# A change to a kernel

A Trainium2 kernel in raw Bass. Each change is traced through the code before it is run; then its result is given, and at the end why.

## The inputs

From the reference program:

~~~python
D_MODEL = 2048
BATCH = 1
SEQ = 256
DEPTH = 2
DEC_BATCH = 8
DEC_SEQ = 1
PAST_LEN = 2048
PAGE_SIZE = 128
N_A_LAYERS = DEPTH // 2
N_B_LAYERS = DEPTH - N_A_LAYERS
RMS_EPS = 1e-6
D_POOL = D_MODEL
POOL_WINDOWS = (2, 4, 8, 16)
N_POOL_GROUPS = len(POOL_WINDOWS)
POOL_GROUP_DIM = D_POOL // N_POOL_GROUPS
POOL_STATE = max(POOL_WINDOWS) - 1
HEAD_DIM = 128
DIL_PATTERNS = ((128, 1), (512, 4), (2048, 16))
N_DIL_GROUPS = len(DIL_PATTERNS)
HEADS_PER_GROUP = D_MODEL // 256
N_KV_HEADS = HEADS_PER_GROUP // 2
KV_DIM = N_KV_HEADS * HEAD_DIM
DIL_BLOCK = 128
MAX_WINDOW = max(w for w, _ in DIL_PATTERNS)
N_MEM = 256
MEM_HEADS = 4
MEM_HEAD_DIM = 128
MEM_DIM = MEM_HEADS * MEM_HEAD_DIM
D_FF = -(-8 * D_MODEL // (3 * 256)) * 256
kernel_name = 'yoco_pool_dilated_mem_decoder_step'
~~~

The reference program's inputs, by name, type and shape:

~~~text
x_prompt: float32 [1, 256, 2048]
x_sample: float32 [8, 1, 2048]
mem_prompt: float32 [1, 256, 2048]
state_pool: float32 [1, 8, 15, 2048]
cache_win_k: float32 [8, 2048, 4, 128]
cache_win_v: float32 [8, 2048, 4, 128]
cache_mem_k: float32 [2, 8, 256, 4, 128]
cache_mem_v: float32 [2, 8, 256, 4, 128]
norm_mix: float32 [2, 2048]
norm_mem_q: float32 [2, 2048]
norm_mem_kv: float32 [2, 2048]
norm_ffn: float32 [2, 2048]
pool_w_in: float32 [1, 2048, 2048]
pool_w_group: float32 [1, 4, 512, 512]
pool_scale: float32 [1, 2048]
pool_w_out: float32 [1, 2048, 2048]
norm_kv: float32 [2048]
w_k_shared: float32 [2048, 512]
w_v_shared: float32 [2048, 512]
dil_w_q: float32 [1, 2048, 3072]
dil_w_o: float32 [1, 1024, 2048]
mem_w_q: float32 [2, 2048, 512]
mem_w_k: float32 [2, 2048, 512]
mem_w_v: float32 [2, 2048, 512]
mem_w_o: float32 [2, 512, 2048]
ffn_w_gate: float32 [2, 2048, 5632]
ffn_w_up: float32 [2, 2048, 5632]
ffn_w_down: float32 [2, 5632, 2048]
norm_final: float32 [2048]
~~~

## The kernel

This version passes the check below. Parts that the changes do not touch are left out, as marked.

~~~python
from contextlib import ExitStack
import numpy as np
import concourse.bass as bass
from concourse import mybir
F32 = mybir.dt.float32
F32R = mybir.dt.float32r
ALU = mybir.AluOpType
ACT = mybir.ActivationFunctionType
AX = mybir.AxisListType
P = 128
D = 2048
DC = D // P
TP = 256
TS = 8
T = TP + TS
# ... lines 16 to 19 left out
KVH = 4
NG = 3
NH = 8
DILS = (1, 4, 16)
PAST = 2048
WIN_KEYS = 128
NST = 15
# ... lines 27 to 29 left out
BLK = 2048
NSPLIT = 4
PARTS = (16, 16, 12)
GAIN = {"memkv": (0, 16), "mix": (32, 48), "memq": (64, 80), "ffn": (96, 112), "kv": (128,), "final": (144,),
# ... lines 34 to 48 left out
N0, G0 = {}, {}
_n = _g = 0
for _name, _nb, _ni in PHASES:
    N0[_name], G0[_name] = _n, _g
    _n += _nb
    _g += _ni
NBLOCKS = _n
TURN0, _t = {}, 0
for _name, _nb, _ni in PHASES:
# ... lines 58 to 64 stand in the diff
    if _l == 0:
        CACHED += [(("dk", b), (b - 1) % 5 if b else 6) for b in range(TS)]
        CACHED += [(("dv", b), (b + 7) % 5) for b in range(TS)]
CACHED_SLOT = dict(CACHED)
CACHED_LAND, _c = {}, [0] * 9
for _k, _s in CACHED:
# ... lines 71 to 77 stand in the diff
STORED = [16, 16, 48, 48, 64, 64]
GAINS_IN = 16 * 7
STAT = {"mem": 1, "mix0": 2, "memq0": 3, "ffn0": 4, "kv": 5, "memq1": 6, "ffn1": 7, "final": 8}
def trunk(nc, a, o):
    (y_p, y_s, pool_p, pool_s, wk_p, wv_p, k_s, v_s, mem_k_p, mem_v_p) = o
    ctx = ExitStack()
    with ctx:
        def sb(name, shape, dt=F32):
            return ctx.enter_context(nc.sbuf_tensor(name, shape, dt))
        def sem(name):
            return ctx.enter_context(nc.semaphore(name))
        raw = sb("raw", [P, 2, BLK])
# ... lines 90 to 92 left out
        with nc.sbuf_tensor("xs", [P, DC, 2, T], F32R) as xs:
            pass
        xs_flat = sb("xs_flat", [P, DC * 2 * T])
        with nc.sbuf_tensor("hA", [P, 8, 2, T], F32R) as hA:
            pass
        hA_flat = sb("hA_flat", [P, 8 * 2 * T])
        with nc.sbuf_tensor("hB", [P, 8, 2, T], F32R) as hB:
            pass
        att = sb("att", [P, 16 * T])
        mKT = sb("mKT", [P, 2, NH_MEM, TP])
        mV = sb("mV", [P, 2, 2, MEMD])
        KT = sb("KT", [P, KVH, T])
        V = sb("V", [P, 2, MEMD])
        mask = sb("mask", [P, NG, 2 * P])
        ident = sb("ident", [P, P])
        ones = sb("ones", [P, P])
        gains = sb("gains", [P, 176])
        R = sb("R", [P, T])
        Rc = sb("Rc", [P, 3])
        ssq = sb("ssq", [P, 2, T])
        eps = sb("eps", [P, 1])
        small = sb("small", [P, 32])
        tmp = sb("tmp", [P, 2360])
# ... lines 116 to 131 left out
        stage = att[:, 0:1024]
        stage2 = att[:, 1024:2048]
        stage_m = tmp[:, 0:1024]
        stage_u = KT[:, :, :].rearrange("p h t -> p (h t)")[:, 0:1024]
# ... lines 136 to 138 left out
        S = tmp[:, 0:1152]
# ... lines 140 to 150 left out
        std = sb("std", [P, T])
        stdc = sb("stdc", [P, 3])
        sq = sb("sq", [P, 2, T])
        acc = ctx.enter_context(nc.psum_tensor("acc", [P, 4, 512], F32))
        ab = ctx.enter_context(nc.psum_tensor("ab", [P, 4, 512], F32))
        ident_in, gains_in, mask_in = sem("ident_in"), sem("gains_in"), sem("mask_in")
        raw_in = [sem("raw_in0"), sem("raw_in1")]
        hi_ready, lo_ready = sem("hi_ready"), sem("lo_ready")
# ... lines 159 to 164 stand in the diff
        silu_ready = sem("silu_ready")
        zeros_ready = sem("zeros_ready")
        s_ready, s_free = sem("s_ready"), sem("s_free")
        nb_ready, e_ready, p_ready = sem("nb_ready"), sem("e_ready"), sem("p_ready")
        t_ready, pt_ready = sem("t_ready"), sem("pt_ready")
        o_ready, os_ready = sem("o_ready"), sem("os_ready")
        scored = sem("scored")
# ... lines 172 to 177 stand in the diff
        vrep_in = sem("vrep_in")
        def counter():
            seen = {}
# ... lines 181 to 190 left out
        def weight_source(n):
# ... lines 192 to 211 left out
            if name == "dq":
                hp, g = divmod(i // 2, NG)
# ... lines 214 to 216 left out
            layer, kind, part = int(name[1]), name[2], int(name[3])
# ... lines 218 to 224 left out
        def raw_as(slot, nk):
            return raw[:, slot, :].rearrange("p (k c) -> p k c", k=nk)
        def cached(key, j=0):
# ... lines 228 to 233 stand in the diff
                return hA_flat[:, 8 * T:8 * T + BLK] if s == 5 else xs_flat[:, s * BLK:(s + 1) * BLK]
            if s == 6:
                return (mKT[:, 0, 0:2, :], mKT[:, 0, 2:4, :])[j].rearrange("p h t -> p (h t)") if j < 2 else mV[:, 0, 0, :]
            return xs_flat[:, (3 * s + j) * MEMD:(3 * s + j + 1) * MEMD]
        def load_cached(eng, key):
            kind, i = key
            done = cached_in[CACHED_SLOT[key]]
            if kind == "mem":
                eng.dma_start(cached(key), a["mem_prompt"][0, i * P:(i + 1) * P, :]).then_inc(done, 16)
            elif kind == "x" and i < 2:
                eng.dma_start(cached(key), a["x_prompt"][0, i * P:(i + 1) * P, :]).then_inc(done, 16)
            elif kind == "x":
                eng.dma_start(cached(key)[0:TS, :], a["x_sample"][:, 0, :]).then_inc(done, 16)
            elif kind == "state":
                eng.dma_start(cached(key)[0:TS * NST, :], a["state_pool"][0].rearrange("b t c -> (b t) c")).then_inc(done, 16)
            elif kind[0] == "m":
                src = a["cache_mem_k" if kind[1] == "k" else "cache_mem_v"][int(kind[2]), 2 * i:2 * i + 2]
                eng.dma_start(cached(key).rearrange("p (b k c) -> p b k c", b=2, k=2),
                              src.rearrange("b (k p) h d -> p b k (h d)", p=P)).then_inc(done, 16)
            else:
                src = a["cache_win_k" if kind == "dk" else "cache_win_v"][i].rearrange("t h d -> t (h d)")
                for g, d in enumerate(DILS):
                    rows = src[PAST - WIN_KEYS * d:PAST, :].rearrange("(p q) c -> p q c", q=d)[:, 0, :]
                    eng.dma_start(cached(key, g), rows).then_inc(done, 16)
        def cached_landed(eng, key):
# ... lines 259 to 264 stand in the diff
            def load_block(n):
                if n >= 2:
                    eng.wait_ge(hi_ready, n - 1)
                    eng.wait_ge(lo_ready, n - 1)
                src = weight_source(n)
                eng.dma_start(raw_as(n % 2, src.shape[1]), src).then_inc(raw_in[n % 2], 16)
            def loop_blocks(name, turns, per, source):
                with eng.Fori(0, turns) as i:
                    for j in range(per):
# ... lines 274 to 276 left out
                        src = source(i, j)
                        eng.dma_start(raw_as(n % 2, src.shape[1]), src).then_inc(raw_in[n % 2], 16)
# ... lines 279 to 281 left out
            for l in range(2):
                for part in range(3):
# ... lines 284 to 289 stand in the diff
                if name in in_loop and n == N0[name]:
                    turns, per = in_loop[name]
                    l, part = int(name[1]), int(name[3])
                    f0 = sum(PARTS[:part])
# ... lines 294 to 298 left out
                            a["ffn_w_down"][l], f0 + 8 * (j % 2), 8, i * 512 + 256 * (j // 2)))
                    n += turns * per
# ... lines 301 to 306 stand in the diff
            following = counter()
            def hi(n, more=0):
# ... lines 309 to 311 left out
                nc.scalar.activation(whi[:, n % NSPLIT, :], raw[:, n % 2, :], ACT.Copy).then_inc(hi_ready, 1)
            def upto(n):
                while at[0] <= min(n, NBLOCKS - 1):
                    hi(at[0])
# ... lines 316 to 322 stand in the diff
                    last = nc.scalar.activation(stdc[0:TS, 2:3], ab[0:TS, 3, 302:303], ACT.Sqrt, bias=eps[0:TS, :],
                                                scale=1.0 / D)
                last.then_inc(std_ready, 1)
# ... lines 326 to 331 left out
            def copy_item(g, out, in_):
                eng.wait_ge(acc_free, g)
                nc.scalar.copy(out, in_).then_inc(acc_free, 1)
# ... lines 335 to 363 left out
            def ffn(l):
                for part in range(3):
# ... lines 366 to 381 left out
                    if part < 2:
                        nd = N0[f"f{l}d{part}"]
                        with eng.Fori(0, 4) as i:
                            for j in range(4):
                                hi(nd + 2 + j, 4 * i)
# ... lines 387 to 399 stand in the diff
            upto(N0["grp"] + 1)
            for gi in range(4):
                upto(N0["grp"] + gi + 2)
                for j in range(2):
# ... lines 404 to 406 left out
                    eng.wait_ge(acc_free, g)
# ... lines 408 to 410 left out
                    last.then_inc(acc_free, 1)
# ... lines 412 to 447 left out
            for b in range(5, TS):
                dil_keys(b)
            dil_samples_exp(1)
            upto(N0["mq1"] + 2)
            root(STAT["memq1"])
# ... lines 453 to 459 stand in the diff
            following = counter()
            def block_ready(n, more=0):
                eng.wait_ge(hi_ready, more + (n + 1))
                eng.wait_ge(lo_ready, more + (n + 1))
            def item_free(g, more=0):
                if g >= 2:
                    eng.wait_ge(acc_free, more + (g - 1))
# ... lines 467 to 474 left out
            def htile(k, width=T):
                h, k = (hA, k) if k < 8 else (hB, k - 8)
                return h[:, k, 0, 0:width], h[:, k, 1, 0:width]
            def xs_wait(gen):
                return lambda k: eng.wait_ge(xs_ready, 16 * GEN[gen] + k + 1)
# ... lines 480 to 495 left out
            def pair_phase(name, items, nb, tile, ready=None, width=T, after_first=None):
                for j in range(items):
                    pair_item(N0[name] + nb * j, G0[name] + j, nb, tile, ready if j == 0 else None, width=width,
                              after_first=after_first if j == 0 else None)
# ... lines 500 to 517 left out
            def value_phase(name, samples, tile=None):
# ... lines 519 to 522 left out
                for i in range(4):
                    block_ready(n + i)
                    s = (n + i) % NSPLIT
                    for c in range(3 if samples else 2):
                        out, t0, tn = (acc[:, 2 * (g % 2) + c, :], c * P, P) if c < 2 else (acc[0:TS, 2 * ((g + 1) % 2), :], TP, TS)
# ... lines 528 to 535 left out
            def turn_item(g, parts):
                item_free(g)
                for rows, j, n, src in parts:
                    last = nc.tensor.transpose(acc[0:rows, 2 * (g % 2) + j // 4, (j % 4) * P:(j % 4) * P + n],
                                               src, ident[0:src.shape[0], 0:src.shape[0]])
# ... lines 541 to 547 stand in the diff
                    for m in range(2):
                        last = mm(ab[0:tn, 3, 300 + c:301 + c], ssq[:, m, c * P:c * P + tn], ones[:, 0:1],
                                  start=m == 0, stop=m == 1)
                last.then_inc(stat_ready, 1)
            def mem_attention(l):
# ... lines 553 to 555 left out
                def scores(h):
                    eng.wait_ge(acc_free, g + h // 2 + 1)
# ... lines 558 to 563 left out
                def turn_probabilities(h):
                    following(eng, p_ready)
                    for k in range(2):
                        for q in range(2):
                            last = nc.tensor.transpose(ab[:, 2, k * TP + q * P:k * TP + (q + 1) * P],
                                                       Pm[:, h % 2, q, k * P:(k + 1) * P], ident[:, :])
                    last.then_inc(t_ready, 1)
                def weigh(h):
                    following(eng, pt_ready)
                    if h:
                        eng.wait_ge(h_ready, h0 + h)
                    for k in range(2):
                        last = mm(ab[:, 3, 0:TP], mV[:, l, k, h * P:(h + 1) * P], PTm[:, k, :], start=k == 0, stop=k == 1)
                    last.then_inc(o_ready, 1)
                def turn_keys(b):
                    key = (f"mk{l}", b // 2)
                    cached_landed(eng, key)
                    rows = cached(key).rearrange("p (b k c) -> p b k c", b=2, k=2)
# ... lines 582 to 597 left out
                def sample_values(b):
# ... lines 599 to 602 left out
                    key = (f"mv{l}", b // 2)
                    cached_landed(eng, key)
                    rows = cached(key).rearrange("p (b k c) -> p b k c", b=2, k=2)
                    r = 32 * (b % 4)
                    for k in range(2):
                        for h in range(NH_MEM):
                            last = mm(ab[r:r + NH_MEM, (3, 0)[b // 4], 0:P], PTzM[:, k, b, h, :],
                                      rows[:, b % 2, k, h * P:(h + 1) * P], start=k == h == 0, stop=k == 1 and h == NH_MEM - 1)
                    last.then_inc(v_used, 1)
                def turn_outputs(q):
                    following(eng, os_ready)
# ... lines 614 to 628 stand in the diff
                sample_scores(1)
                weigh(2)
                turn_probabilities(3)
                sample_scores(2)
                weigh(3)
# ... lines 634 to 655 left out
            def dil_scores(h):
                a_, hh, kv = (h // 2) % 2, h % 2, h // 2
                eng.wait_ge(acc_free, G0["dq"] + 3 * (h // 2) + 3)
                if h:
                    eng.wait_ge(s_free, h)
                for g in range(NG):
                    mm(ab[:, g // 2, (g % 2) * TP:(g % 2 + 1) * TP], qd[:, a_, g, hh, P:TP], KT[:, kv, 0:TP],
                       start=True, stop=True)
                for g in range(NG):
                    last = mm(ab[:, 2, g * P:(g + 1) * P], qd[:, a_, g, hh, 0:P], KT[:, kv, 0:P], start=True, stop=True)
                last.then_inc(s_ready, 1)
            def dil_turn(h):
                following(eng, p_ready)
                if h:
                    eng.wait_ge(h_ready, hd + h)
                for j, c in enumerate((TP, 0, P)):
                    last = nc.tensor.transpose(ab[:, 3, j * P:(j + 1) * P], Pn[:, c:c + P], ident[:, :])
                last.then_inc(t_ready, 1)
            def dil_out(h):
                following(eng, pt_ready)
                v = slice((h // 2) * P, (h // 2 + 1) * P)
                mm(ab[:, 3, 0:TP], V[:, 0, v], PT[:, 0:TP], start=True, stop=False)
                mm(ab[:, 3, P:TP], V[:, 1, v], PT[:, TP:TP + P], start=False, stop=True).then_inc(o_ready, 1)
            gk = G0["dk"]
            def dil_turn_keys(b):
                cached_landed(eng, ("dk", b))
                for part in range(2):
                    turn_item(gk + 2 * b + part, [(P, i, P, cached(("dk", b), j // 4)[:, (j % 4) * P:(j % 4 + 1) * P])
                                                  for i, j in enumerate(range(6 * part, 6 * part + 6))])
            def dil_sample_scores(b):
                eng.wait_ge(acc_free, gk + 2 * b + 2)
                if b == 0:
                    eng.wait_ge(s_free, NH)
                r = 32 * (b % 4)
                for g in range(NG):
                    for kv in range(KVH):
                        last = mm(ab[r:r + NH, b // 4, g * 129:(g + 1) * 129], QzD[:, g, b, kv, :],
                                  KTb[:, b % 2, KVH * g + kv, :], start=g == kv == 0,
                                  stop=kv == KVH - 1, skip_group_check=True)
                last.then_inc(scored, 1)
# ... lines 696 to 700 left out
            def dil_sample_values(b):
# ... lines 702 to 707 left out
                for g in range(NG):
                    for kv in range(KVH):
                        last = mm(ab[r:r + NH, (3, 0)[b // 4], 0:P], PTzD[:, g, b, kv, :],
                                  cached(("dv", b), g)[:, kv * P:(kv + 1) * P], start=g == kv == 0,
                                  stop=g == NG - 1 and kv == KVH - 1)
                last.then_inc(v_used, 1)
            def dil_turn_outputs(q):
                following(eng, os_ready)
                nc.tensor.transpose(ab[:, 1 + q, 0:P], Os[:, q, :], ident[:, :]).then_inc(t_ready, 1)
# ... lines 717 to 731 stand in the diff
                dil_turn_keys(6)
                dil_turn_samples(0)
                dil_sample_scores(5)
                dil_turn_keys(7)
                dil_sample_scores(6)
# ... lines 737 to 757 left out
            pair_item(N0["memk0"], G0["memk0"], 2, xtile, xs_wait("memkv0"), width=TP)
            pair_item(N0["memk0"] + 2, G0["memk0"] + 1, 2, xtile, width=TP, after_first=lambda: statistics(STAT["mem"], TP, 2))
            def memory_keys_out(l):
                eng.wait_ge(acc_free, G0[f"memk{l}"] + 2)
                turn_item(G0[f"memkt{l}"], [(P, 4 * c + h, P, mKT[:, l, h, c * P:(c + 1) * P])
# ... lines 763 to 769 stand in the diff
                if c < 2:
                    for j in range(2):
                        turn_item(G0["xt"] + 2 * c + j, [(P, m, P, rows[:, (8 * j + m) * P:(8 * j + m + 1) * P])
                                                         for m in range(8)])
                else:
# ... lines 775 to 778 left out
                    last.then_inc(turned, 1)
# ... lines 780 to 791 left out
            def ffn(l):
                for part in range(3):
# ... lines 794 to 806 left out
                    else:
                        for q in range(4):
                            quad_item(N0[d_] + 3 * q, G0[d_] + 2 * q, 3, htile, h_wait(base) if q == 0 else None)
            def mem_layer(l):
                mem_attention(l)
                eng.wait_ge(h_ready, H0[f"m{l}"] + 5)
                for i in range(4):
                    quad_item(N0[f"mo{l}"] + i, G0[f"mo{l}"] + 2 * i, 1, htile, None)
                ffn(l)
            mem_layer(0)
            pair_phase("ksh", 2, 2, xtile, xs_wait("kv"), after_first=lambda: statistics(STAT["kv"], T, 3))
            value_phase("vsh", True)
# ... lines 819 to 847 stand in the diff
            at = [0]
            following = counter()
            def lo(n, more=0):
# ... lines 851 to 854 left out
                v.tensor_tensor(wlo[:, n % NSPLIT, :], raw[:, n % 2, :], whi[:, n % NSPLIT, :].bitcast(F32),
                                ALU.subtract).then_inc(lo_ready, 1)
            def upto(n):
                while at[0] <= min(n, NBLOCKS - 1):
                    lo(at[0])
                    at[0] += 1
            def block_used(n, more=0, half=2):
                eng.wait_ge(half_used, more * 2 + (2 * n + half))
            def banks(g, width=T):
                return acc[:, 2 * (g % 2):2 * (g % 2) + 2, 0:width]
            def columns(g):
                return acc[:, 2 * (g % 2):2 * (g % 2) + 2, :].rearrange("p b (s c) -> p (b s) c", c=P)
            def twice(ap):
# ... lines 868 to 883 stand in the diff
                for m in (m0, m0 + 1):
                    v.scalar_tensor_tensor(out=dst(m, 1), in0=x[:, m, 0:width], scalar=gains[:, gain + m:gain + m + 1],
                                           in1=dst(m, 0).bitcast(F32), op0=ALU.mult, op1=ALU.subtract).then_inc(xs_ready, 1)
            def add_x(g, m0, gain=None):
                dst = x[:, m0:m0 + 2, :]
                v.tensor_tensor(dst, banks(g), dst, ALU.add).then_inc(acc_free, 1)
# ... lines 890 to 901 stand in the diff
            v.memset(eps[:, :], EPS)
            v.memset(ab[:, :, :], 0.0).then_inc(zeros_ready, 1)
            for c in range(2):
# ... lines 905 to 924 stand in the diff
                for j in range(2):
                    block_used(N0[f"memk{l}"] + 2 * j + 1)
                    g = G0[f"memk{l}"] + j
                    v.tensor_tensor(mKT[:, l, 2 * j:2 * j + 2, :], banks(g, TP), twice(R[:, 0:TP]), ALU.mult).then_inc(acc_free, 1)
                    upto(ahead + 2 * j)
            def memory_values(l):
# ... lines 931 to 934 left out
                last.then_inc(acc_free, 1)
                eng.wait_ge(turned, TURN0[f"memkt{l}"] + 1)
# ... lines 937 to 950 left out
            for j in range(2):
                g = G0["st"] + j
                eng.wait_ge(turned, TURN0["st"] + j + 1)
                for q in range(2):
                    w = 2 << (2 * j + q)
                    rows = columns(g)[:, 4 * q:4 * q + 4, 0:TS * NST].rearrange("p s (b t) -> p s b t", t=NST)
# ... lines 957 to 1035 left out
            def samples_out(bank, heads, q):
                src = ab[:, bank, 0:P].rearrange("p (m r) -> p r m", r=32)[:, 0:heads, :]
                dst = [hA[:, 0:heads, part, TP + 4 * q:TP + 4 * q + 4] for part in range(2)]
# ... lines 1039 to 1041 left out
            def mem_attention(l):
# ... lines 1043 to 1057 left out
                def head_turned():
                    following(eng, t_ready)
                    v.tensor_copy(PTm[:, :, :].rearrange("p k t -> p (k t)"), ab[:, 2, :]).then_inc(pt_ready, 1)
                def head_finish(h):
                    following(eng, o_ready)
                    head_out(h, None)
# ... lines 1064 to 1069 left out
                def samples_turned(q):
                    following(eng, t_ready)
                    cols = ab[:, 2, 0:2 * P].rearrange("p (k m r) -> p k m r", k=2, r=32)
                    dst = PTzM.rearrange("p k b h c -> p k b (h c)")
# ... lines 1074 to 1076 left out
                def samples_rows(q):
                    eng.wait_ge(v_used, VU0[f"m{l}"] + 4 * q + 4)
                    v.tensor_copy(Os[:, q, :], ab[:, (3, 0)[q], 0:P]).then_inc(os_ready, 1)
                eng.wait_ge(stored[0], STORED[2 if l == 0 else 4])
                eng.wait_ge(stored[1], STORED[3 if l == 0 else 5])
# ... lines 1082 to 1087 left out
                upto(mo + 1)
                head_max(0)
                head_max(1)
# ... lines 1091 to 1106 stand in the diff
                head_turned()
                head_finish(3)
                upto(mo + 3)
# ... lines 1110 to 1129 left out
            def ffn(l, gain):
                for part in range(3):
# ... lines 1132 to 1160 left out
                    if part < 2:
                        nd, gd = N0[f"f{l}d{part}"], G0[f"f{l}d{part}"]
                        with eng.Fori(0, 4) as i:
                            for j in range(2):
# ... lines 1165 to 1167 left out
                                dst = x[:, bass.ds(4 * i + 2 * j, 2), :]
# ... lines 1169 to 1207 left out
            def dil_max(h):
                following(eng, s_ready)
                S1 = S[:, 0:768].rearrange("p (g j) -> p g j", g=NG)
                S0 = S[:, 768:1152].rearrange("p (g j) -> p g j", g=NG)
                v.tensor_tensor(S1, ab[:, 0:2, :].rearrange("p b (g j) -> p (b g) j", j=TP)[:, 0:NG, :], mask[:, :, :], ALU.add)
                v.tensor_tensor(S0, ab[:, 2, 0:384].rearrange("p (g j) -> p g j", g=NG), mask[:, :, P:2 * P], ALU.add).then_inc(s_free, 1)
                eng.drain()
                maxima([(S[:, 0:768], 0, AX.X), (S[:, 768:1152], 1, AX.X)])
            def dil_probabilities():
                inverses(0)
                for (c, w, o_) in ((0, TP, 0), (768, P, TP)):
                    v.tensor_tensor(Pn[:, o_:o_ + w], S[:, c:c + w], S[:, c + w:c + 2 * w], ALU.add)
                eng.drain()
                for (c, w, o_) in ((0, TP, 0), (768, P, TP)):
                    v.tensor_tensor(Pn[:, o_:o_ + w], Pn[:, o_:o_ + w], S[:, c + 2 * w:c + 3 * w], ALU.add)
                eng.drain()
                for i, (w, o_) in enumerate(((TP, 0), (P, TP))):
                    last = v.tensor_scalar(Pn[:, o_:o_ + w], Pn[:, o_:o_ + w], small[:, 12 + i:13 + i], None, ALU.mult)
                last.then_inc(p_ready, 1)
            def dil_turned():
                following(eng, t_ready)
                v.tensor_copy(PT[:, :], ab[:, 3, 0:384]).then_inc(pt_ready, 1)
# ... lines 1230 to 1238 stand in the diff
                    upto(n + 2)
                    if j % 2:
                        block_used(n)
                        dst = qd[:, hp % 2, j // 2]
# ... lines 1243 to 1249 stand in the diff
                maxima([(ab[:, q, 0:387], 16 + q, AX.X)])
            def dil_samples_probabilities(q):
                inverses(16 + q, 1)
                v.tensor_scalar(PsDf[:, q, :], PsDf[:, q, :], small[:, 28 + q:29 + q], None, ALU.mult).then_inc(p_ready, 1)
                eng.drain()
                v.tensor_reduce(small[:, 8 + q:9 + q], PsD[:, q, :, P], AX.X, ALU.add)
            def dil_samples_turned(q):
                following(eng, t_ready)
                cols = ab[:, 2, 0:3 * P].rearrange("p (g m r) -> p g m r", g=NG, r=32)
                dst = PTzD.rearrange("p g b k h -> p g b (k h)")
# ... lines 1260 to 1262 left out
            def dil_samples_rows(q):
                eng.wait_ge(v_used, VU0["dil"] + 4 * q + 4)
                v.scalar_tensor_tensor(out=Os[:, q, :], in0=Vrep[:, q, :], scalar=small[:, 8 + q:9 + q],
                                       in1=ab[:, (3, 0)[q], 0:P], op0=ALU.mult, op1=ALU.add).then_inc(os_ready, 1)
            upto(N0["do"] + 2)
            dil_max(6)
# ... lines 1269 to 1276 stand in the diff
            v.memset(PTzD, 0.0)
            eng.drain()
            dil_samples_max(0)
# ... lines 1280 to 1284 left out
            eng.wait_ge(vrep_in, 16 * TS)
# ... lines 1286 to 1291 left out
            eng.drain()
            for j in range(8):
                n = N0["do"] + j
                upto(n + 2)
                block_used(n)
# ... lines 1297 to 1314 stand in the diff
            def squares(done, width=T):
                for j in range(8):
                    done(j)
                    src = x[:, 2 * j:2 * j + 2, 0:width]
                    gp.tensor_tensor((sq if j else ssq)[:, :, 0:width], src, src, ALU.mult)
                    eng.drain()
                    if j:
# ... lines 1322 to 1324 left out
                        eng.drain()
            def taken(g):
                eng.wait_ge(acc_free, g + 1)
            def by_item(g):
                return lambda j: taken(g + j)
            def load_memory_rows(l):
# ... lines 1331 to 1336 left out
                for i in range(1, 4):
                    eng.wait_ge(turned, TURN0[f"mk{l}"] + 2 * i)
                    load_cached(eng, (f"mv{l}", i))
            later = [(key, s) for key, s in CACHED if key[0][0] == "d" and key != ("dk", 0)]
            for j, name in enumerate(("norm_mem_kv", "norm_mix", "norm_mem_q", "norm_ffn")):
                eng.dma_start(gain_rows[32 * j:32 * (j + 1), 0:P], a[name].rearrange("l (m p) -> (l m) p", p=P)).then_inc(gains_in, 16)
            for j, name in enumerate(("norm_kv", "norm_final")):
# ... lines 1344 to 1357 stand in the diff
            eng.dma_start(mem_k_p[1, 0].rearrange("(c p) h d -> p c (h d)", p=P),
                          stage2.rearrange("p (c k) -> p c k", c=2)).then_inc(stored[1], 16)
            for j in range(2):
                taken(G0["ut"] + j)
                src, cols = (stage_m, stage_u)[j], slice(1024 * j, 1024 * (j + 1))
                eng.dma_start(pool_p[0, 0, :, cols], src[0:NST, :]).then_inc(stored[j], 16)
                eng.dma_start(pool_s[0, :, NST - 1, cols], src[NST:NST + TS, :]).then_inc(stored[j], 16)
# ... lines 1365 to 1378 left out
            for b in range(TS):
                r = 32 * (b % 4)
                dst = Vrep[r:r + NH, b // 4, :]
                src = v_s[b, 0].rearrange("k (o d) -> k o d", o=1).to_broadcast([KVH, 2, P])
                eng.dma_start(dst, src).then_inc(vrep_in, 16)
            eng.wait_ge(half_used, 2 * N0["do"])
            for i, (key, _) in enumerate(later):
                if i >= 5:
                    kind, b = later[i - 5][0]
                    if kind == "dk":
                        eng.wait_ge(turned, TURN0["dk"] + 2 * (b + 1))
                    else:
                        eng.wait_ge(v_used, VU0["dil"] + b + 1)
                load_cached(eng, key)
            squares(by_item(G0["do"]))
# ... lines 1394 to 1406 stand in the diff
_INS = ["x_prompt", "x_sample", "mem_prompt", "state_pool", "cache_win_k", "cache_win_v", "cache_mem_k", "cache_mem_v",
        "norm_mix", "norm_mem_q", "norm_mem_kv", "norm_ffn", "pool_w_in", "pool_w_group", "pool_scale", "pool_w_out",
# ... lines 1409 to 1434 left out
~~~

## The check

Each version is built for the chip and then run in the instruction-level simulator with its race detector on. The run must end, and the outputs must be finite and agree with the reference within bounds. A version can fail by a data race, a semaphore race, a deadlock, NaN or inf, wrong values, a read of memory that it has not written, or a refusal by the build. The simulator fills memory that was never written with NaN and refuses most reads of bytes that still belong to an earlier tile.

## Change 1, to the kernel above

~~~diff
--- before.py
+++ after.py
@@ -58,7 +58,7 @@
     if _nb == 0:
         TURN0[_name] = _t
         _t += _ni
-CACHED = [(("mem", 0), 7), (("mem", 1), 8), (("x", 0), 0), (("x", 1), 1), (("x", 2), 3), (("state", 0), 2)]
+CACHED = [(("mem", 0), 7), (("mem", 1), 8), (("x", 0), 4), (("x", 1), 1), (("x", 2), 3), (("state", 0), 2)]
 for _l in range(2):
     CACHED += [((f"mk{_l}", i), s) for i, s in enumerate((5, 0, 1, 2))]
     CACHED += [((f"mv{_l}", i), s) for i, s in enumerate((3, 5, 0, 1))]
@@ -71,7 +71,7 @@
     _c[_s] += 48 if _k[0][0] == "d" else 16
     CACHED_LAND[_k] = _c[_s]
 H0 = {"p": 0, "z": 8, "m0": 16, "f0": 21, "dil": 43, "m1": 52, "f1": 57}
-GEN = {"memkv0": 0, "memkv1": 1, "mix0": 2, "memq0": 3, "ffn0": 4, "kv": 5, "mix1": 6, "memq1": 7, "ffn1": 8}
+GEN = {"memkv0": 0, "mix0": 1, "memq0": 2, "ffn0": 3, "kv": 4, "mix1": 5, "memq1": 6, "ffn1": 7}
 E0 = {"m0": 0, "dil": NH_MEM + 2, "m1": NH_MEM + 2 + NH + 2}
 SC0 = {"m0": 0, "dil": TS, "m1": 2 * TS}
 VU0 = {"m0": 0, "dil": TS, "m1": 2 * TS}
@@ -159,6 +159,7 @@
         half_used = sem("half_used")
         turned = sem("turned")
         acc_free = sem("acc_free")
+        high_ready, low_ready = sem("high_ready"), sem("low_ready")
         xs_ready = sem("xs_ready")
         h_ready = sem("h_ready")
         ssq_ready, stat_ready, std_ready = sem("ssq_ready"), sem("stat_ready"), sem("std_ready")
@@ -172,6 +173,8 @@
         v_used = sem("v_used")
         cached_in = [sem(f"cached_in{i}") for i in range(9)]
         y_ready = sem("y_ready")
+        y_out = [sem("y_out0"), sem("y_out1")]
+        y_stored = sem("y_stored")
         stored = [sem("stored0"), sem("stored1")]
         out_done = sem("out_done")
         vs_done = sem("vs_done")
@@ -228,6 +231,8 @@
             s = CACHED_SLOT[key]
             if key[0] == "mem":
                 return hA_flat[:, key[1] * BLK:(key[1] + 1) * BLK]
+            if key == ("x", 0):
+                return tmp[:, 0:BLK]
             if key[0] in ("x", "state"):
                 return xs_flat[:, s * BLK:(s + 1) * BLK]
             if key[0][0] == "m":
@@ -259,6 +264,13 @@
             eng.wait_ge(cached_in[CACHED_SLOT[key]], CACHED_LAND[key])
         def landed(eng, n, more=0):
             eng.wait_ge(raw_in[n % 2], more * 8 + 16 * (n // 2 + 1))
+        xg = xs_flat[:, 0:DC * T].rearrange("p (m t) -> p m t", m=DC)
+        def output_item(k):
+            c, j = divmod(k, 2)
+            rows, dst = (P, raw[:, c, :]) if c < 2 else (TS, att[0:TS, 0:D])
+            g = G0["y"] + k
+            src = acc[0:rows, 2 * (g % 2):2 * (g % 2) + 2, :].rearrange("p b c -> p (b c)")
+            return rows, dst[:, 1024 * j:1024 * (j + 1)], src, Rc[0:rows, c:c + 1]
         block = ctx.enter_context(nc.Block())
         @block.sync
         def _(eng):
@@ -284,6 +296,9 @@
                     in_loop[f"f{l}g{part}"] = (PARTS[part] // 2, 4)
                     if part < 2:
                         in_loop[f"f{l}d{part}"] = (4, 4)
+            load_cached(eng, ("mem", 0))
+            eng.dma_start(ident[:, :], a["c_ident"]).then_inc(ident_in, 16)
+            load_cached(eng, ("mem", 1))
             n = 0
             while n < NBLOCKS:
                 name = [p for p, nb, _ in PHASES if nb and N0[p] <= n][-1]
@@ -301,6 +316,12 @@
                     continue
                 load_block(n)
                 n += 1
+            for c in range(3):
+                for k in range(2):
+                    eng.wait_ge(y_out[k], c + 1)
+                dst, src = (y_p[0, c * P:(c + 1) * P, :], raw[:, c, :]) if c < 2 else (y_s[:, 0, :], att[0:TS, 0:D])
+                eng.dma_start(dst, src).then_inc(y_stored, 16)
+            eng.wait_ge(y_stored, 16 * 3)
         @block.scalar
         def _(eng):
             at = [0]
@@ -316,7 +337,8 @@
                     at[0] += 1
             def root(k, width=T, cols=0):
                 eng.wait_ge(stat_ready, k)
-                last = nc.scalar.activation(std[:, 0:width], ab[:, 3, 0:width], ACT.Sqrt, bias=eps[:, :], scale=1.0 / D)
+                if width:
+                    last = nc.scalar.activation(std[:, 0:width], ab[:, 3, 0:width], ACT.Sqrt, bias=eps[:, :], scale=1.0 / D)
                 if cols:
                     last = nc.scalar.activation(stdc[:, 0:2], ab[:, 3, 300:302], ACT.Sqrt, bias=eps[:, :], scale=1.0 / D)
                 if cols == 3:
@@ -387,13 +409,17 @@
                         at[0] = nd + 18
                     else:
                         at[0] = n + 4 * turns + 2
-            load_cached(eng, ("mem", 0))
-            eng.dma_start(ident[:, :], a["c_ident"]).then_inc(ident_in, 16)
-            load_cached(eng, ("mem", 1))
             eng.dma_start(mask[:, :, :], a["c_mask"]).then_inc(mask_in, 16)
             eng.dma_start(invc, a["c_inv"]).then_inc(mask_in, 16)
             eng.wait_ge(zeros_ready, 1)
-            upto(N0["memk0"] + 4)
+            upto(1)
+            eng.wait_ge(acc_free, G0["xload"] + 1)
+            for m in range(DC):
+                c = GAIN["memkv"][1] + m
+                nc.scalar.activation((hA, hB)[m // 8][:, m % 8, 0, 0:TP], x[:, m, 0:TP], ACT.Copy,
+                                     scale=gains[:, c:c + 1]).then_inc(high_ready, 1)
+                if m % 4 == 3:
+                    upto(2 + m // 4)
             root(STAT["mem"], TP, 2)
             upto(N0["win"] + 2)
             root(STAT["mix0"])
@@ -453,7 +479,14 @@
             mem_attention(1)
             ffn(1)
             upto(NBLOCKS - 1)
-            root(STAT["final"])
+            nc.scalar.preload_act_table(ACT.Sqrt)
+            root(STAT["final"], 0, 3)
+            for k in range(1, 6, 2):
+                eng.wait_ge(turned, TURN0["y"] + k + 1)
+                if k == 1:
+                    eng.wait_ge(y_out[0], 1)
+                rows, dst, src, r = output_item(k)
+                nc.scalar.activation(dst, src, ACT.Copy, scale=r).then_inc(y_out[1], 1)
         @block.tensor
         def _(eng):
             mm = nc.tensor.matmul
@@ -541,7 +574,7 @@
                 last.then_inc(turned, 1)
             def statistics(k, width=T, cols=0):
                 eng.wait_ge(ssq_ready, k)
-                for m in range(2):
+                for m in range(2 if width else 0):
                     last = mm(ab[:, 3, 0:width], ones[:, :], ssq[:, m, 0:width], start=m == 0, stop=m == 1)
                 for c in range(cols):
                     tn = P if c < 2 else TS
@@ -614,15 +647,15 @@
                     nc.tensor.transpose(ab[:, 1 + q, 0:P], Os[:, q, :], ident[:, :]).then_inc(t_ready, 1)
                 pair_item(N0[f"mq{l}"], g, 2, xtile, xs_wait(f"memq{l}"), after_first=lambda: statistics(STAT[f"memq{l}"]))
                 pair_item(N0[f"mq{l}"] + 2, g + 1, 2, xtile, after_first=lambda: (scores(0), scores(1)))
+                turn_probabilities(0)
                 turn_keys(0)
-                turn_probabilities(0)
+                weigh(0)
                 scores(2)
+                turn_probabilities(1)
                 turn_keys(1)
-                weigh(0)
-                turn_probabilities(1)
                 scores(3)
+                weigh(1)
                 turn_keys(2)
-                weigh(1)
                 sample_scores(0)
                 turn_probabilities(2)
                 turn_keys(3)
@@ -717,15 +750,15 @@
             def dil_last():
                 dil_scores(6)
                 dil_turn_keys(0)
+                dil_scores(7)
                 dil_turn(6)
+                dil_turn_keys(1)
                 dil_out(6)
-                dil_scores(7)
-                dil_turn_keys(1)
                 dil_sample_scores(0)
                 dil_turn(7)
                 dil_turn_keys(2)
+                dil_sample_scores(1)
                 dil_out(7)
-                dil_sample_scores(1)
                 for b in range(2, 5):
                     dil_turn_keys(b + 1)
                     dil_sample_scores(b)
@@ -763,7 +796,7 @@
                                             for c in range(2) for h in range(NH_MEM)])
             value_phase("memv0", False)
             memory_keys_out(0)
-            pair_phase("memk1", 2, 2, htile, xs_wait("memkv1"), TP)
+            pair_phase("memk1", 2, 2, htile, lambda k: eng.wait_ge(low_ready, k // 2 + 1), TP)
             for c in range(3):
                 cached_landed(eng, ("x", c))
                 rows = cached(("x", c))
@@ -819,29 +852,34 @@
             eng.wait_ge(acc_free, G0["ksh"] + 2)
             turn_item(G0["kt"], [(P, 4 * c + h, P, KT[:, h, c * P:(c + 1) * P]) for c in range(2) for h in range(KVH)])
             turn_item(G0["kt"] + 1, [(TS, h, P, KT[:, h, TP:T]) for h in range(KVH)])
-            steps = [lambda h: dil_scores(h), lambda h: dil_turn(h), lambda h: (dil_out(h), dil_scores(h + 1)),
+            steps = [lambda h: dil_scores(h), lambda h: dil_scores(h + 1), lambda h: dil_turn(h), lambda h: dil_out(h),
                      lambda h: dil_turn(h + 1), lambda h: dil_out(h + 1)]
             for hp in range(4):
                 for g in range(NG):
                     n, gi = N0["dq"] + 6 * hp + 2 * g, G0["dq"] + 3 * hp + g
                     first = (lambda hp=hp, g=g: steps[2 * g](2 * hp - 2)) if hp else None
                     pair_item(n, gi, 2, xtile, xs_wait("mix1") if hp == g == 0 else None, after_first=first)
-                    if hp and g < 2:
+                    if hp:
                         steps[2 * g + 1](2 * hp - 2)
             dil_last()
             eng.wait_ge(h_ready, hd + NH + 1)
             pair_phase("do", 8, 1, htile)
             mem_layer(1)
-            statistics(STAT["final"])
-            for c in range(3):
-                for j in range(2 if c < 2 else 1):
-                    g = G0["y"] + 2 * c + j
-                    eng.wait_ge(y_ready, 1)
-                    if c < 2:
-                        turn_item(g, [(P, m, P, x[:, 8 * j + m, c * P:(c + 1) * P]) for m in range(8)])
-                    else:
-                        for half in range(2):
-                            turn_item(g + half, [(TS, m, P, x[:, 8 * half + m, TP:T]) for m in range(8)])
+            for k in range(6):
+                c, j = divmod(k, 2)
+                g = G0["y"] + k
+                eng.wait_ge(y_ready, 4 * j + 4)
+                if k == 2:
+                    statistics(STAT["final"], 0, 3)
+                if k < 2:
+                    item_free(g)
+                else:
+                    eng.wait_ge(y_out[k % 2], k // 2)
+                rows, t0 = (P, c * P) if c < 2 else (TS, TP)
+                for m in range(8):
+                    last = nc.tensor.transpose(acc[0:rows, 2 * (g % 2) + m // 4, (m % 4) * P:(m % 4 + 1) * P],
+                                               xg[:, 8 * j + m, t0:t0 + rows], ident[:, :])
+                last.then_inc(turned, 1)
         @block.vector
         def _(eng):
             v = nc.vector
@@ -868,16 +906,16 @@
                 return ap.rearrange("p (o t) -> p o t", o=1).to_broadcast([P, 2, ap.shape[1]])
             def rms(k, width=T, cols=0):
                 eng.wait_ge(std_ready, k)
-                last = v.reciprocal(R[:, 0:width], std[:, 0:width])
+                if width:
+                    v.reciprocal(R[:, 0:width], std[:, 0:width])
                 if cols:
                     v.reciprocal(Rc[:, 0:2], stdc[:, 0:2])
                 if cols == 3:
                     v.reciprocal(Rc[0:TS, 2:3], stdc[0:TS, 2:3])
                 eng.drain()
-            def split_x(gain, m0, width=T, to=None):
+            def split_x(gain, m0, width=T):
                 def dst(m, part):
-                    t, m = (xs, m) if to is None else (to[m // 8], m % 8)
-                    return t[:, m, part, 0:width]
+                    return xs[:, m, part, 0:width]
                 for m in (m0, m0 + 1):
                     v.tensor_scalar(dst(m, 0), x[:, m, 0:width], gains[:, gain + m:gain + m + 1], None, ALU.mult)
                 eng.drain()
@@ -890,12 +928,17 @@
                 eng.drain()
                 if gain is not None:
                     split_x(gain, m0)
+                else:
+                    for m in (m0, m0 + 1):
+                        c = GAIN["final"][0] + m
+                        last = v.tensor_scalar(xg[:, m, :], x[:, m, :], gains[:, c:c + 1], None, ALU.mult)
+                    last.then_inc(y_ready, 1)
             def split_h(h, t, src, tn=2):
                 v.tensor_copy(h[:, t, 0, :], src)
                 eng.drain()
                 v.tensor_tensor(h[:, t, 1, :], src, h[:, t, 0, :].bitcast(F32), ALU.subtract).then_inc(h_ready, 1)
             def stage_item(g, k, rows, width=2 * 512):
-                dst = (stage_m, stage2, stage_m, stage_u, stage, stage2)[k]
+                dst = (stage_u, stage2, stage_m, stage_u, stage, stage2)[k]
                 flat = acc[0:rows, 2 * (g % 2):2 * (g % 2) + 2, :].rearrange("p b c -> p (b c)")
                 v.tensor_copy(dst[0:rows, 0:width], flat[:, 0:width]).then_inc(acc_free, 1)
             v.memset(ones[:, :], 1.0)
@@ -905,20 +948,13 @@
                 for j in range(2):
                     eng.wait_ge(turned, TURN0["memload"] + 2 * c + j + 1)
                     v.tensor_copy(x[:, 8 * j:8 * j + 8, c * P:(c + 1) * P], columns(G0["memload"] + 2 * c + j)).then_inc(acc_free, 1)
-                if c == 0:
-                    upto(0)
             eng.wait_ge(turned, TURN0["xload"] + 1)
             v.tensor_copy(gains[:, :], acc[:, 2 * (G0["xload"] % 2), 0:176]).then_inc(acc_free, 1)
             eng.drain()
             for m in range(0, DC, 2):
                 split_x(GAIN["memkv"][0], m, TP)
-                if m == 6:
-                    upto(1)
-            upto(3)
-            for m in range(0, DC, 2):
-                split_x(GAIN["memkv"][1], m, TP, (hA, hB))
-                if m == 6:
-                    upto(4)
+                if m in (2, 8):
+                    upto(m // 8)
             upto(5)
             rms(STAT["mem"], TP, 2)
             def memory_keys(l, ahead):
@@ -1091,16 +1127,16 @@
                 head_probabilities(0)
                 head_probabilities(1)
                 upto(mo + 2)
+                head_turned()
                 queries(1)
                 eng.drain()
                 v.tensor_copy(QzM.rearrange("p b h c -> p (h c) b")[:, 0:16:NH_MEM + 1, :], qm[:, :, TP:T])
+                head_finish(0)
                 head_turned()
                 head_max(2)
-                head_finish(0)
-                head_turned()
                 head_max(3)
+                head_finish(1)
                 head_probabilities(2)
-                head_finish(1)
                 head_probabilities(3)
                 head_turned()
                 head_finish(2)
@@ -1230,9 +1266,8 @@
             def dil_finish(h):
                 following(eng, o_ready)
                 head_out(h, None)
-            steps = [lambda h: (dil_max(h), dil_probabilities()), lambda h: dil_turned(),
-                     lambda h: (dil_finish(h), dil_max(h + 1), dil_probabilities()), lambda h: dil_turned(),
-                     lambda h: dil_finish(h + 1)]
+            steps = [lambda h: (dil_max(h), dil_probabilities()), lambda h: None, lambda h: (dil_turned(), dil_max(h + 1)),
+                     lambda h: (dil_finish(h), dil_probabilities()), lambda h: dil_turned(), lambda h: dil_finish(h + 1)]
             for hp in range(4):
                 for j in range(6):
                     n, g = N0["dq"] + 6 * hp + j, G0["dq"] + 3 * hp + j // 2
@@ -1243,7 +1278,7 @@
                         v.tensor_tensor(dst, banks(g), twice(R[:, :]), ALU.mult).then_inc(acc_free, 1)
                         eng.drain()
                         v.tensor_copy(QzD[:, j // 2, :, hp, 2 * hp:2 * hp + 2], dst[:, :, TP:T].rearrange("p h b -> p b h"))
-                    if hp and j < 5:
+                    if hp:
                         steps[j](2 * hp - 2)
             def dil_samples_max(q):
                 eng.wait_ge(scored, SC0["dil"] + 4 * q + 4)
@@ -1269,8 +1304,8 @@
             dil_probabilities()
             upto(N0["do"] + 3)
             dil_turned()
+            dil_max(7)
             dil_finish(6)
-            dil_max(7)
             dil_probabilities()
             dil_turned()
             dil_finish(7)
@@ -1297,18 +1332,11 @@
                 add_x(G0["do"] + j, 2 * j, GAIN["memq"][1])
             mem_layer(1)
             ffn(1, None)
-            rms(STAT["final"])
-            for m in range(DC):
-                last = v.scalar_tensor_tensor(out=x[:, m, :], in0=x[:, m, :], scalar=gains[:, GAIN["final"][0] + m:GAIN["final"][0] + m + 1],
-                                              in1=R[:, :], op0=ALU.mult, op1=ALU.mult)
-            last.then_inc(y_ready, 1)
-            for c in range(3):
-                rows, dst = (P, raw[:, c, :]) if c < 2 else (TS, att[0:TS, 0:D])
-                for j in range(2):
-                    g = G0["y"] + 2 * c + j
-                    eng.wait_ge(turned, TURN0["y"] + 2 * c + j + 1)
-                    v.tensor_copy(dst[:, 1024 * j:1024 * (j + 1)],
-                                  acc[0:rows, 2 * (g % 2):2 * (g % 2) + 2, :].rearrange("p b c -> p (b c)")).then_inc(acc_free, 1)
+            rms(STAT["final"], 0, 3)
+            for k in range(0, 6, 2):
+                eng.wait_ge(turned, TURN0["y"] + k + 1)
+                rows, dst, src, r = output_item(k)
+                v.tensor_scalar(dst, src, r, None, ALU.mult).then_inc(y_out[0], 1)
         @block.gpsimd
         def _(eng):
             gp = nc.gpsimd
@@ -1344,14 +1372,25 @@
                 eng.dma_start(gain_rows[16 * j:16 * (j + 1), P:2 * P], a[name].rearrange("(m p) -> m p", p=P)).then_inc(gains_in, 16)
             eng.dma_start(gain_rows[32:48, P:2 * P], a["pool_scale"].rearrange("l (m p) -> (l m) p", p=P)).then_inc(gains_in, 16)
             squares(lambda j: taken(G0["memload"] + 3), TP)
+            load_cached(eng, ("x", 0))
+            taken(G0["xload"])
+            for m in range(0, DC, 2):
+                h, k, c = (hA, hB)[m // 8], m % 8, GAIN["memkv"][1] + m
+                gain = gains[:, c:c + 2].rearrange("p (m o) -> p m o", o=1).to_broadcast([P, 2, TP])
+                gp.tensor_tensor(sq[:, :, 0:TP], x[:, m:m + 2, 0:TP], gain, ALU.mult)
+                eng.drain()
+                eng.wait_ge(high_ready, m + 2)
+                gp.tensor_tensor(h[:, k:k + 2, 1, 0:TP], sq[:, :, 0:TP], h[:, k:k + 2, 0, 0:TP].bitcast(F32),
+                                 ALU.subtract).then_inc(low_ready, 1)
+                eng.drain()
             eng.wait_ge(half_used, 2 * N0["memk1"])
-            for key in (("x", 0), ("x", 1), ("x", 2), ("state", 0)):
+            for key in (("x", 1), ("x", 2), ("state", 0)):
                 load_cached(eng, key)
             eng.dma_start(pool_s[0, :, 0:NST - 1, :], a["state_pool"][0, :, 1:NST, :]).then_inc(out_done, 16)
             taken(G0["memkt0"])
             eng.dma_start(mem_v_p[0, 0].rearrange("(c p) h d -> p c (h d)", p=P), mV[:, 0, :, :]).then_inc(out_done, 16)
             eng.dma_start(mem_k_p[0, 0].rearrange("(c p) h d -> p c (h d)", p=P),
-                          stage_m.rearrange("p (c k) -> p c k", c=2)).then_inc(stored[0], 16)
+                          stage_u.rearrange("p (c k) -> p c k", c=2)).then_inc(stored[0], 16)
             squares(lambda j: taken(G0["xt"] + 4))
             taken(G0["memkt1"])
             eng.dma_start(mem_v_p[1, 0].rearrange("(c p) h d -> p c (h d)", p=P), mV[:, 1, :, :]).then_inc(out_done, 16)
@@ -1394,13 +1433,7 @@
             load_memory_rows(1)
             squares(by_item(G0["mo1"]))
             squares(by_item(G0["f1d2"]))
-            for c in range(3):
-                taken(G0["y"] + 2 * c + 1)
-                if c < 2:
-                    eng.dma_start(y_p[0, c * P:(c + 1) * P, :], raw[:, c, :]).then_inc(out_done, 16)
-                else:
-                    eng.dma_start(y_s[:, 0, :], att[0:TS, 0:D]).then_inc(out_done, 16)
-            eng.wait_ge(out_done, 16 * 7)
+            eng.wait_ge(out_done, 16 * 4)
             eng.wait_ge(stored[0], STORED[4])
             eng.wait_ge(stored[1], STORED[5])
             eng.wait_ge(vs_done, 16)
~~~

### Trace

1. Hunks, in diff order.
 - `CACHED`: ("x",0) moves from slot 0 to 4.
 - `GEN`: "memkv1" dropped, later entries lowered by one.
 - New semaphores `high_ready`, `low_ready`, `y_out[0..1]`, `y_stored`.
 - `cached`: ("x",0) lives in `tmp[:, 0:BLK]`.
 - `xg` (4224 columns of `xs_flat`) and `output_item`.
 - sync: mem/ident loads moved in, y stores added.
 - scalar: `root` width 0, high halves for layer 1 memory, odd y items.
 - tensor: `statistics` width 0, memory and dilated attention reordered, memk1 waits on `low_ready`, y transposes from `xg`.
 - vector: `rms`, `split_x`, `add_x` (writes `xg`), `stage_item` 0 to `stage_u`, reorders, even y items.
 - gpsimd: early x0 load, low halves, store source, y stores removed, `out_done` 64.

2. Slot 4. x0 adds the first 16 to `cached_in[4]`. Its other users are dk 5, dv 2 and dv 7, at 48 each. `CACHED_LAND` is rebuilt from the list, giving 16, 64, 112, 160 in list order. Slot 0 loses 16 in the same calculation. Counts agree.

3. Does anything else hold `tmp` while x0 is there? The printed early user was `stage_m`, in stage item 0, and `(stage_u, stage2, stage_m, ...)` moves it to KT, with the store reading `stage_u` too. Views at lines 116 to 131, 136 to 138 and 140 to 150, `gain_rows` and `invc` among them, are left out. If `gain_rows` lay in `tmp`, x0 would land before `taken(G0["xload"])`. No printed line places it there.

4. Is `stage_u` stored before its next write at k=3? Store 0 raises `stored[0]` to 16. Item k=2 goes to `stage_m`, then k=3 to `stage_u`. The stage waits sit in lines left out; the old order of k=0 and k=2 on one buffer needed `stored[0]` at 16 before k=2, and k=3 follows on the same queue. KT has 4*264 = 1056 columns, so 1024 fit, and KT proper is written at "ksh", after `mem_attention(0)` has waited for 48 on both.

5. xs generations. `split_x(..., (hA, hB))` gave 16 `xs_ready` increments and is gone; mix0 now starts at 16*1 and ffn1 at 16*7. The consumers name GEN entries, so the removal balances.

6. High and low halves. Scalar waits `acc_free >= G0["xload"]+1`, posted by the copy into `gains`, behind the copies into `x` on the in-order Vector queue. That also proves the mem rows in `hA_flat` were transposed. Scalar posts 16 `high_ready`. Gpsimd at m=0 waits 2, at m=8 waits 10, at m=14 waits 16, posting 8 `low_ready`. PE waits `k // 2 + 1`: 1 for k=0, 5 for k=8, 8 for k=15. Drains stand between the `sq` write, its read and the next write; `squares` ends with a drain. All gpsimd operands are SBUF, each core on its own partitions. The next write of `x` follows the xt transposes, which PE issues after the eighth low wait.

7. Can block splitting stall at the start? Scalar does hi 0 and 1, then hi 2 to 5 after m=3, 7, 11, 15. Vector does lo 0 at m=2, lo 1 at m=8, then 2 to 5. hi 4 needs block 0 used; memk0 item 0 needs blocks 0 and 1 and the xs chunks, none of which needs gpsimd's lows. hi 5 needs block 1, the same item. `root` needs the stats, whose squares precede the lows on gpsimd. No cycle.

8. Memory attention. PE: turn 0, keys 0, weigh 0, scores 2, turn 1, keys 1, scores 3, weigh 1, keys 2, samples 0, turn 2. Vector: turned 0, queries 1, finish 0, turned 1, max 2, max 3, finish 1, probabilities 2 and 3, turned 2.
 - Bank 2: turn 1 follows weigh 0, which waits `pt_ready` 1; turn 2 follows weigh 1.
 - `PTm`: turned 1 follows finish 0 (`o_ready` 1), turned 2 follows finish 1.
 - Bank 3: weigh 1 waits `h_ready` at h0+1.
 - `Pm`: heads 2 and 3 begin after turned 0 and 1.
 - scores 2 needs queries 1, which needs turned 0, which needs only turn 0. Keys 1 needs queries 1.
 The scalar order is left out; max 2 depends on nothing behind keys 1 on PE, so scalar's key copies and exponentials meet no new cycle visible here.

9. Dilated loop, hp=1, h=0. PE: scores 0, scores 1, turn 0, out 0, turn 1, out 1. Vector: max 0 and probabilities; nothing; turned 0, max 1; finish 0, probabilities; turned 1; finish 1. Scores 1 overwrites banks 0 to 2 only after `s_free >= 1`, from max 0. Turn 1 rewrites bank 3 after `h_ready` hd+1, from finish 0. `PT` is rewritten after finish 0. `Pn` is rewritten after turned 0. S is rewritten by max 1 after probabilities 0. hp=3 repeats this with h=4. lo n+4 in step 2 needs only block n, already used.

10. `dil_last`. Scores 7 waits `s_free` 7, from max 6. Keys 1 comes after turn 6, and max 7 needs only scores 7 and turn 6, both ahead of it. So whichever of exp 7 or keys 0 comes first on scalar, keys 1 gets its bank. Samples 0 waits `s_free` 8, from max 7. Samples 1 writes bank 0 rows 32 on; out 7 writes bank 3. Closed.

11. `xg`. Does its write hit xs chunks still being read? The adds in the last part come after PE has used the f1d2 blocks, issued after every gate and up matmul; the Trainium skill's TensorE page says matmuls start and complete in program order. The drain precedes the read of `x`. Eight pairs post `y_ready` 1 to 8; PE waits 4 for chunks 0 to 7 and 8 for 8 to 15. A gainless `add_x` elsewhere would add counts; the visible calls carry a gain, `ffn(1, None)` apart. Gain columns 144 to 159 fit 176.

12. y items. k=0 and 1 wait by `item_free`; k=2 waits `y_out[0]` 1, k=5 waits `y_out[1]` 2. Statistics stand before the k=2 wait for output, so the root, `Rc` and output 0 can follow: no deadlock. Even items use one bank pair, odd items the other, so Vector and scalar never share a bank, the hazard the skill's PSUM page warns of. Scalar's k=1 wait for `y_out[0]` orders `Rc` and Vector's last reads of `raw`; Vector's lo waits cover scalar's reads. Six turns match the old six (4 plus two halves). Normalising after the transpose is the same product, since Rc is per token.

13. Width 0: `statistics` and `root` still bind `last` through cols=3. Rc columns 0 to 2 are written before use.

14. Stores. Sync waits both `y_out` at 1, 2, 3 and then `y_stored` 48. `out_done` falls from 7 to 4, three stores moved. Each `y_out` has one incrementing engine.

15. Operands: Copy with a [P,1] scale is within what the ScalarE page allows an ACTIVATE. `preload_act_table` is a builder call that the Trainium skill does not describe; nothing printed contradicts it.

16. No fault is established. The riskiest access is the early DMA into `tmp`, cleared of its printed rival by `stage_item` using `stage_u`; the unseen views remain a risk, as does the scalar call. The overwrite of xs by `xg` closes through the order of PE's blocks. The forecast is a pass.

Verdict before the run: it passes the check (chance of passing: 80 in 100).

### Result

The version passed the check.

## Why change 1 passed

A near version failed with a data race:

~~~text
RaceCondition: Single-core race (core 0)
READ(gains) without proper synchronization with prior op WRITE(gains) which is DVE instruction #8, but this READ is only synchronized with DVE instructions through #7.
Prior Instruction I-12553 : DVE TensorCopy wait:S[turned]>=5 out=[dt.float32@gains_set:[[176, 128], [1, 176]]] in=[dt.float32@acc_set:[[2048, 128], [1, 176]]]  update:S[acc_free]++1
Current Instruction I-15739 :  PL TensorTensor out=[dt.float32@sq_set:[[528, 128], [264, 2], [1, 256]]] in=[dt.float32@x_set:[[4224, 128], [264, 2], [1, 256]], dt.float32@gains_set+16:[[176, 128], [1, 2], [0, 256]]] op=AluOpType.mult 
~~~

From that version to this one:

~~~diff
--- before.py
+++ after.py
@@ -1374,4 +1374,5 @@
             squares(lambda j: taken(G0["memload"] + 3), TP)
             load_cached(eng, ("x", 0))
+            taken(G0["xload"])
             for m in range(0, DC, 2):
                 h, k, c = (hA, hB)[m // 8], m % 8, GAIN["memkv"][1] + m
~~~

The easiest place to break was gpsimd's new first read of `gains`. `gp.tensor_tensor(sq[:, :, 0:TP], x[:, m:m + 2, 0:TP], gain, ALU.mult)` runs at m=0 before `eng.wait_ge(high_ready, m + 2)`, so that wait cannot cover it. The earlier `squares(lambda j: taken(G0["memload"] + 3), TP)` waits only for the last copy into `x`. The copy into `gains` is the next item and posts the next `acc_free`.

`taken(G0["xload"])` means `acc_free >= G0["xload"] + 1`, which that copy's own increment meets. Without the line, the message pairs I-12553, the DVE TensorCopy into `gains`, with I-15739, the PL TensorTensor. The reader is synchronized only through DVE #7; the writer is #8. The printed `gains_set+16` with two columns is `GAIN["memkv"][1]` at m=0.

The deciding rule is that a read on one engine must be ordered behind another engine's write. It comes from the message, and the skill's architecture page agrees: engines synchronize only through semaphores. On the scalar queue, `eng.wait_ge(acc_free, G0["xload"] + 1)` does the same for its `gains` operand.

What the near version would read on a chip is not run.

The trace in hindsight. The forecast was right, but the verdict did not rest on the line the near version lacks. Step 6 lists scalar's `acc_free` wait and gpsimd's `high_ready` waits, yet never asks what orders gpsimd's first read of `gains`. Step 3 quotes `taken(G0["xload"])` only for `gain_rows`, and step 16 ranks the DMA into `tmp` as riskiest.



Steps 3, 4 and 8 rested partly on left-out lines: the views of `tmp`, the stage waits and scalar's order. Step 15 left `preload_act_table` open. The pass settles these for the simulator and the build, though not for a chip.

To carry over. When work moves to another engine, check for each operand of its first instruction that another engine writes, a small shared table like `gains` included, that a wait placed before that instruction reaches the operand's own writer; a wait that reaches only another operand's earlier writer, or one placed after the read, does not serve.
